# A change to a kernel

A Trainium2 kernel in raw Bass. Each change is traced through the code before it is run; then its result is given, and at the end why.

## The inputs

From the reference program:

~~~python
D_MODEL = 1024
BATCH = 1
SEQ = 256
DEPTH = 1
GRID_W = 64
CTX_LEN = 256
RMS_EPS = 1e-6
SHORT_CONV = 3
D_HYENA = 512
HYENA_ORDER = 2
HYENA_EMB_BANDS = 16
HYENA_EMB_DIM = 1 + 2 * HYENA_EMB_BANDS
HYENA_FILTER_HIDDEN = 64
HYENA_DECAY_TARGET = 1e-2
HYENA_MIN_DECAY = math.log(HYENA_DECAY_TARGET) / 1.5
HYENA_MAX_DECAY = math.log(HYENA_DECAY_TARGET) / 0.3
MLSTM_HEADS = 4
MLSTM_HEAD_DIM = 128
D_MLSTM = MLSTM_HEADS * MLSTM_HEAD_DIM
MLSTM_CHUNK = 128
N_BRANCHES = 2
HY_COLS = (HYENA_ORDER + 1) * D_HYENA
ML_COLS = 4 * D_MLSTM
GATE_COLS = 4 * MLSTM_HEADS
MERGE_COLS = N_BRANCHES * D_MODEL
ML_START = HY_COLS
GATE_START = ML_START + ML_COLS
MERGE_START = GATE_START + GATE_COLS
D_IN_PROJ = MERGE_START + MERGE_COLS
N_EXPERTS = 16
EC_CAPACITY_FACTOR = 2
D_FF_EXPERT = 2 * D_MODEL
DEPTH_2 = 2
HEAD_DIM = 64
ATTN_GROUPS = ((128, 1), (512, 4), (2048, 16))
N_GROUPS = len(ATTN_GROUPS)
HEADS_PER_GROUP = 6
N_ATTN_HEADS = N_GROUPS * HEADS_PER_GROUP
def setup_inputs(seed=0):
    out = dict(first_inputs(seed))
    for name, value in second_inputs(seed + 1).items():
        if name != "x":
            out[name + "_2"] = value
    return out
def setup_inputs(seed=0):
    import zlib
    import numpy as np
    out = dict(_drawn_inputs(seed))
    spreads = {}
    factors = {'b_ada': 3.164,
     'norm_mix_g': 8.0,
     'norm_ffn_g': 38.953,
     'hy_f_b1': 8.0,
     'hy_f_w2': 2.803,
     'hy_f_b2': 7.081,
     'hy_f_w3': 2.897,
     'ml_norm_g': 64.0,
     'rel_bias_2': 8.0,
     'b_in_2': 8.0,
     'ctx': 8.0,
     'c_ctx': 8.0,
     'b_in': 4.856,
     'ml_conv': 8.0,
     'w_branch_ml': 2.889,
     'final_norm_g': 2.704}
    for name, (base, spread) in spreads.items():
        noise = np.random.default_rng([zlib.crc32(name.encode()), seed]).standard_normal(out[name].shape)
        drawn = base * np.exp(spread * noise) if base else spread * noise
        out[name] = __import__('jax').numpy.asarray(drawn.astype(out[name].dtype))
    for name, factor in factors.items():
        out[name] = (out[name] * factor).astype(out[name].dtype)
    return out
~~~

## The kernel

This version passes the check below. Parts that the changes do not touch are left out, as marked.

~~~python
from contextlib import ExitStack
import numpy as np
import concourse.bass as bass
from concourse import mybir
F32 = mybir.dt.float32
F32R = mybir.dt.float32r
ACT = mybir.ActivationFunctionType
ALU = mybir.AluOpType
AX = mybir.AxisListType
P = 128
T = 256
D = 1024
# ... lines 13 to 28 left out
BIG = 1e4
# ... lines 30 to 49 left out
    def add(self, name, n, engines="V"):
# ... lines 51 to 202 left out
def kernel_program(nc, a, k, out):
    U = plan_units()
    with ExitStack() as ctx:
        def sb(name, cols, rows=P):
            return ctx.enter_context(nc.sbuf_tensor(name + "_sb", [rows, cols], F32))
        def sem(name):
            return ctx.enter_context(nc.semaphore(name))
        bank = [ctx.enter_context(nc.psum_tensor(f"bank{i}", [P, 512], F32)) for i in range(8)]
        arena_r = {}
        with ExitStack() as places:
            def part_tensor(name, cols):
                return places.enter_context(nc.sbuf_tensor(name + "_parts", [P, cols], F32R))
            ring_r, hT_r, hT_low, at = part_tensor("ring", RING * SLOT), part_tensor("hT", KD * T), part_tensor("hT_low", KD * T), 0
            for off, size in PART_PLACES:
                if off > at:
                    part_tensor(f"no{off}", off - at)
                arena_r[off] = part_tensor(f"arena{off}", size)
                at = off + size
        ring = sb("ring", RING * SLOT)
        hT = sb("hT", KD * T)
        hT_2 = sb("hT_2", KD * T)
        arena = sb("arena", ARENA)
        x = sb("x", 2 * D)
        ident = sb("ident", P)
        colA = sb("colA", P)
# ... lines 228 to 233 stand in the diff
            n = int(np.prod(dims))
            v = arena[:, off:off + n]
            if len(dims) == 2:
                return v.rearrange("p (a b) -> p a b", a=dims[0])
            if len(dims) == 3:
                return v.rearrange("p (a b c) -> p a b c", a=dims[0], b=dims[1])
            if len(dims) == 4:
                return v.rearrange("p (a b c d) -> p a b c d", a=dims[0], b=dims[1], c=dims[2])
            return v
        def parts(off, k):
            base = max(o for o in arena_r if o <= off)
            return arena_r[base][:, off - base:off - base + k * T].rearrange("p (k t) -> p k t", k=k)
        x3 = x[:].rearrange("p (t d) -> p t d", t=2)
        hT3 = hT[:].rearrange("p (k t) -> p k t", k=KD)
        ones = sb("ones", P)
        filtK = region(0, 2, 2, 2, 512)
        filt = region(4096, 2, 2, 2, 512)
        gates = region(4096, 16, T)
        adarows = [region(at, 4, 512) for at in (8192, 13312, 13312)]
        zhy = region(8192, 12, T)
        win = region(10240, 2, 512)
        w3 = region(11264, 2048)
# ... lines 256 to 271 left out
        tri = region(23592, 2, 2, T)
# ... lines 273 to 332 left out
        hTp = tuple(v.rearrange("p k t -> p (k t)").rearrange("p (k s t) -> p k s t", k=KD // 2, s=2)
                    for v in (hT_r[:].rearrange("p (k t) -> p k t", k=KD), parts(26752, KD)))
        yaTp = (parts(23936, 3), parts(23168, 3))
        ybTp = tuple(v.rearrange("p k t -> p (k t)").rearrange("p (k s t) -> p k s t", k=8, s=2)
                     for v in (parts(4608, 16), parts(11520, 16)))
        mergedp = (parts(0, 8), parts(8704, 8))
        hFp = (parts(0, NF), parts(NF * T, NF))
        hx_pair = (hT_r[:].rearrange("p (k t) -> p k t", k=KD), hT_low[:].rearrange("p (k t) -> p k t", k=KD))
        modulated = region(17424, KD, T)
        hc_pair = (parts(15376, KD), parts(17424, KD))
        z_pair = (parts(9216, 4), parts(10240, 4))
        yb_pair = (parts(13312, 4), parts(27688, 4))
        merged_pair = (parts(0, KD), parts(2048, KD))
        wg_pair = tuple(wg_parts[:, KD * 16 * i:KD * 16 * (i + 1)].rearrange("p (k c) -> p k c", k=KD) for i in range(2))
        gT = arena[0:16, 7680:8192]
        distmask = arena[0:AH, 21536:21920]
        relbuf = distmask
        onehot = arena[0:32, 21920:22304]
        rel_bias = arena[0:32, 22304:22322]
        skipb = arena[0:1, 22336:23360]
        adacol = sb("adacol", 96)
        adaT = adacol[:].rearrange("p (j s) -> p j s", s=2)
        gcol = sb("gcol", 32)
        rows = arena[0:4, 4096:4096 + 3136]
        gl = sb("gl", 64 + 32 + 32)
        cst = sb("cst", 8)
        mcols = sb("mcols", 48 + 16)
        w_gate = sb("w_gate", KD * 16)
        b_rows = sb("b_rows", 512 + 16)
        pT = (tuple(arena[:, 22016 + 384 * i:22400 + 384 * i] for i in range(3)),
              (hT_2[:, 1152:1536], hT_2[:, 1536:1920], b_rows[:, 0:384]))
        inv_diag = sm[:, 128:640].rearrange("p (n t q) -> p n t q", n=2, t=2)
        soft = (sm[:, 56:64], sm[:, 112:120])
        dftw = sb("dftw", 2)
        selsum = sb("selsum", 2)
        sel4 = sb("sel4", 512, 4)
        fb = sb("fb", 2, 64)
        def rw(i):
            return rows[0:4, i * 512:(i + 1) * 512]
# ... lines 372 to 377 stand in the diff
        pack_ac_loads = [
            (colA[0:108], a["pack_a"]),
            (colC[0:66].rearrange("p (l c) -> p l c", l=2), a["pack_c"].rearrange("l p c -> p l c")),
        ]
        sin1_loads = [(emb[0:33], k["emb"]), (w1s[0:33], a["hy_f_w1"][0]), (fb[:, 0:1], a["hy_f_b1"].rearrange("a b -> b a"))]
        sin2_loads = [(w2s[0:64], a["hy_f_w2"][0]), (fb[:, 1:2], a["hy_f_b2"].rearrange("a b -> b a"))]
        table_loads = [
            (dft.rearrange("p a b c -> p (a b c)"), k["dft"]), (dftw[:], k["dftw"]),
        ]
        small_loads = [(distmask, k["distmask"]), (onehot, k["onehot"]), (rel_bias, a["rel_bias_2"])]
        late_loads = [
            (selsum[:], k["selsum"]),
            (tri.rearrange("p a b c -> p (a b c)"), k["tri"]), (sel4[:], k["sel4"]),
            (w_gate[:].rearrange("p (k c) -> p k c", k=KD),
             a["w_in"][0].rearrange("(k p) c -> p k c", p=P)[:, :, GATE0:MERGE0]),
            (b_rows[:, 0:512], spread_row(a["b_in"], ML0 + 1024, 512)),
            (b_rows[:, 512:528], spread_row(a["b_in"], GATE0, 16)),
        ]
        names = """x_landed ctx_landed pack_b_landed pack_ac_landed tables_landed sin1_landed sin2_landed w3_landed
            win_landed skip_landed small_landed late_landed x_high x_split c_high c_split out_landed pre_hi pre_lo wg_split yb_split z_split ctx_var ctx_sqrt cst_set x_norm ctx_norm filt_sum sin_arg1
            sin_arg2 sin1_ready sin2_ready silu_c cols_ready conv_done qk_ready vaug_ones lf_ready
            m_ready softplus_arg softplus_l w_row_arg w_row inter_arg inter_rows w_arg w_exp hm_ready
            y_spec z_folded half_dft_landed merged_ready bc_diag dve_step act_step var_ready sqrt_ready unit_done freed_act
            freed_dve rel_saved rel_ready moe_landed xn2_ready x1_ready aff_ready rank_ready sel_ready
# ... lines 402 to 408 stand in the diff
        half_landed = [sem(f"half{i}_landed") for i in range(RING)]
        def w_cols(w, c0, width):
            v = w.rearrange("(k p) c -> p k c", p=P)[:, :, c0:c0 + width]
            h = v.shape[1] // 2
            return [((0, h * width), v[:, 0:h]), ((h * width, (v.shape[1] - h) * width), v[:, h:])]
        def w_rows(w, r0, nk):
            v = w[r0:r0 + nk * P].rearrange("(k p) c -> p k c", p=P)
            h = (nk + 1) // 2
            return [((0, h * D), v[:, 0:h]), ((h * D, (nk - h) * D), v[:, h:])]
        w_in, w_ada = a["w_in"][0], a["w_ada"][0]
        slots = []
        S_ADA = {}
        def ada_slot(batch, i):
            S_ADA[batch, i] = len(slots)
            slots.append((w_cols(w_ada, 512 * (4 * batch + i), 512), U.at(f"ada{batch}.{i}")))
        split_slots = []
        def split_slot(v, unit, i):
            h = v.shape[1] // 2
            size = h * v.shape[2]
            split_slots.append(len(slots))
            slots.append(([((0, size), v[:, 0:h]), ((size, size), v[:, h:])], U.at(unit, i)))
        def by_k(w):
            return w.rearrange("(k p) c -> p k c", p=P)
# ... lines 432 to 482 left out
        def add_half(key, src, unit, part=False):
# ... lines 484 to 486 left out
            halves.append((src, tuple(src.shape[1:]), unit, n_part if part else None))
# ... lines 488 to 531 left out
        def half(n, t=ring):
            o, (kk, c) = ((N_POST + n) % RING) * SLOT, halves[n][1]
            return tuple(t[:, b:b + kk * c].rearrange("p (k c) -> p k c", k=kk) for b in (o, o + HALF))
# ... lines 535 to 561 left out
        block = ctx.enter_context(nc.Block())
        @block.sync
        def _(sp):
            def load(n, parts):
                for (off, size), src in parts:
# ... lines 567 to 571 left out
            def expert_load(e, c, place=None, halved=False):
# ... lines 573 to 575 left out
                if halved:
                    dst = expert_slot(place, n)
                    sp.dma_start(dst[:, 0:n // 2], src[:, 0:n // 2]).then_inc(expert_landed[place % XRING], 16)
                    sp.dma_start(dst[:, n // 2:n], src[:, n // 2:n]).then_inc(s["last_half_landed"], 16)
                    return
                sp.dma_start(expert_slot(place, n), src).then_inc(expert_landed[place % XRING], 16)
            sp.dma_start(ident[:], k["ident"]).then_inc(s["pack_b_landed"], 16)
            sp.dma_start(colB[0:80], a["pack_b"]).then_inc(s["pack_b_landed"], 16)
            for n, (parts, last) in enumerate(slots):
                if n >= RING:
# ... lines 586 to 590 left out
                    if n in (RING, RING + 2):
                        sp.wait_ge(s["slab_used"], (n - RING) // 2 + 1)
                    else:
                        sp.wait_ge(s["unit_done"], slots[n - RING][1] + 1)
                if n == S_KC:
                    (off, size), src = parts[0]
                    dst = ring[:, (n % RING) * SLOT + off:(n % RING) * SLOT + off + size]
                    sp.dma_start(dst.rearrange("p (k c) -> p k c", k=src.shape[1]), src).then_inc(s["key_landed"], 16)
                    sp.sem_inc(landed[n % RING], 16)
                load(n, parts[1:] if n == S_KC else parts)
# ... lines 601 to 604 left out
                if n == S_KC:
                    sp.dma_start(ctxn, a["ctx"][0].rearrange("(t p) d -> p t d", p=P)).then_inc(s["ctx_landed"], 16)
            wait_emptied(sp, "hT")
            sp.wait_ge(s["unit_done"], U.at("uf1", 3) + 1)
            def first_load(j, landed, parts=(0, 1)):
                for q in parts:
# ... lines 611 to 637 left out
            for n, (src, _, _, _) in enumerate(halves):
# ... lines 639 to 645 left out
                for l in range(DEPTH_2):
                    i = n - half_at["va", l] - RING
                    if n == (RING - 1 if l == 0 else half_at["ff", 0] + RING + 3):
                        if l == 0:
                            sp.wait_ge(s["slots_used"], EXPERTS * PER_EXPERT)
                        sp.dma_start(vbias_a, spread_row(a["b_in_2"], l * IN2 + V_A, AH * AD)).then_inc(s["vb_landed"], 16)
# ... lines 652 to 677 left out
        def _(pool):
# ... lines 679 to 689 left out
            for dst, src in late_loads:
                g.dma_start(dst, src).then_inc(s["late_landed"], 16)
            g.memset(vx[:, :, :, 128:129], 1.0)
            g.memset(vc[:, :, :, 128:129], 1.0).then_inc(s["vaug_ones"], 1)
            def low_parts(m0, m1):
                for m in range(m0, m1):
# ... lines 696 to 698 left out
                    for q in range(4):
                        c = slice(512 * q, 512 * q + 512)
                        ins = g.tensor_tensor(low[:, c], raw[:, c], high[:, c].bitcast(F32), ALU.subtract)
# ... lines 702 to 710 left out
            for n in range(len(halves)):
                pool.wait_ge(s["hi_ready"], n + 1)
                low, high = half(n, ring_r)
                if n == 1:
                    for q in range(4):
                        g.tensor_tensor(low[:, q], half(n)[0][:, q], high[:, q].bitcast(F32), ALU.subtract).then_inc(s["first_lo"], 1)
# ... lines 717 to 719 left out
                g.tensor_tensor(low, half(n)[0], high.bitcast(F32), ALU.subtract).then_inc(s["lo_ready"], 1)
        @block.scalar
        def _(act):
            A = nc.scalar
            chain = [0]
            def link(ins):
                chain[0] += 1
                ins.then_inc(s["act_step"], 1)
                act.wait_ge(s["act_step"], chain[0])
# ... lines 729 to 752 left out
            def ada_row(batch, i):
# ... lines 754 to 756 left out
                give(A.copy(adarows[batch][:, i], b[:]))
            root(1, sm[:, 8:10], sm[:, 4:6])
            give(A.copy(adarows[0][:, 1], take("ada0.0")[:]))
            for i in range(4):
                give(A.copy(modulated[:, 2 * i:2 * i + 2].rearrange("p k t -> p (k t)"), take("hx", i)[:]))
# ... lines 762 to 764 left out
            def high_part(n):
# ... lines 766 to 772 left out
                A.copy(part(n, 1), part(n, 0, ring if n < N_PRE else arena)).then_inc(s["pre_hi"], 1)
# ... lines 774 to 785 left out
            for d in range(BY_DVE, KD):
                A.activation(modulated[:, d], modulated[:, d], ACT.Identity, scale=gcol[:, d:d + 1],
                             bias=adaT[:, d, 0:1]).then_inc(s["x_mod_act"], 1)
            act.wait_ge(s["x_mod_act"], KD - BY_DVE)
            act.wait_ge(s["x_mod_dve"], BY_DVE)
            A.copy(hx_pair[0], modulated).then_inc(s["x_high"], 1)
# ... lines 792 to 800 left out
                    for j in range(2):
                        c = C_BIN + tile0 + 2 * i + j
                        ins = A.activation(praw[:, (k + i) % 4, j], b[:, j * T:(j + 1) * T], ACT.Identity,
                                           bias=colA[:, c:c + 1])
                    ins.then_inc(s["freed_act"], 1)
            def silu_conv(k, dst):
                act.wait_ge(s["conv_done"], k + 1)
                A.activation(dst, dst, ACT.Silu).then_inc(s["qk_ready"], 1)
            raw("kx", 2, 16, 0)
            act.wait_ge(s["x_split"], 1)
            modulate("hc", modulated, 8, 1)
            wait_emptied(act, "hc")
            A.copy(hc_pair[0], modulated).then_inc(s["c_high"], 1)
            raw("kc", 2, 16, 2)
            act.wait_ge(s["rel_ready"], 1)
            act.dma_start(rel_table, relbuf.unsqueeze(1).broadcast_to([AH, P, 384])).then_inc(s["rel_saved"], 16)
            high_part(S_V)
            high_part(S_V + 1)
            act.wait_ge(s["tables_landed"], 16 * len(table_loads))
            for i in range(0, 8, 2):
                b = take("filtK", i)
                o, f, q = i // 4, (i // 2) % 2, i % 2
                give(A.activation(filtK[:, o, q, f], b[:], ACT.Identity, scale=dftw[:, f:f + 1]))
# ... lines 824 to 829 stand in the diff
            silu_conv(3, kcT[:, 2:4])
            high_part(S_Q)
            high_part(S_Q + 1)
            raw("q0", 1, 12, 4)
            act.wait_ge(s["softplus_arg"], 1)
            link(A.activation(gl[:, 96:128], gl[:, 96:128], ACT.Exp, scale=-1.0))
            A.activation(gl[:, 96:128], gl[:, 96:128], ACT.Ln, bias=cst[:, 1:2]).then_inc(s["softplus_l"], 1)
            raw("q1", 1, 14, 5)
            ada_row(1, 2)
            high_part(S_HY[0])
            high_part(S_HY[0] + 1)
            silu_conv(4, qT[:, 0:2])
            silu_conv(5, qT[:, 2:4])
            act.wait_ge(s["w_row_arg"], 1)
            for d in range(2):
                ins = A.activation(rw(5)[:, d * T:(d + 1) * T], rw(1)[:, d * T:(d + 1) * T], ACT.Exp,
                                   bias=rsm[:, 2 + d:3 + d])
            ins.then_inc(s["w_row"], 1)
            high_part(S_HY[1])
            raw("hy0", 2, 0, 6)
            high_part(S_HY[1] + 1)
            ada_row(2, 0)
            act.wait_ge(s["inter_arg"], 1)
# ... lines 853 to 862 left out
            for i in range(4):
                b = take("state", i)
                give(A.copy(CA[:, i].rearrange("p d c -> p (d c)"), b[:, 0:258]))
# ... lines 866 to 898 left out
            def turned_rows(o):
# ... lines 900 to 902 left out
                give(A.copy(unat[:, 0], b[:]))
            def spread_copies(name, dst):
                for i in range(2):
                    give(A.copy(dst[:, 512 * i:512 * i + 512], take(name, i)[:]))
# ... lines 907 to 924 left out
            for t in range(2):
                for i in range(2):
                    give(A.copy(hT3[:, 4 * i:4 * i + 4, t * P:(t + 1) * P],
# ... lines 928 to 930 left out
            act.wait_ge(s["soft_arg"], 1)
            A.activation(affn.rearrange("p t e -> p (t e)"), affn.rearrange("p t e -> p (t e)"), ACT.Exp).then_inc(s["aff_exp"], 1)
            def expert(e, last=False):
# ... lines 934 to 938 left out
                A.copy(ysb, bank[0][:, 0:T]).then_inc(s["y_evac"], 1)
# ... lines 940 to 944 left out
            def high_parts(count):
                for n in range(high_made[0], min(count, len(halves))):
                    act.wait_ge(half_landed[n % RING], 16 * (n // RING + 1))
                    A.copy(half(n, ring_r)[1], half(n)[0]).then_inc(s["hi_ready"], 1)
# ... lines 949 to 961 left out
            def set_aside(name, i, c=None):
                high_parts(halves_by(name, 2 * i + 1) + AHEAD)
                for j in range(2):
# ... lines 965 to 967 left out
                    if n >= 3:
                        act.wait_ge(s["folded"], n - 2)
                    A.activation(spare[:, n % 3], bank[u % 8][:, T:2 * T], ACT.Identity,
                                 bias=0.0 if c is None else colC[:, c + j:c + j + 1]).then_inc(s["spared"], 1)
            def take_folded(name, i=0, c=None):
# ... lines 973 to 975 left out
                act.wait_ge(s["folded"], folds[0])
# ... lines 977 to 980 left out
            def high_x(name, t):
                for i in range(2):
                    u = U.at(f"{name}.{t}", i)
                    act.wait_ge(s["unit_done"], u + 1)
                    A.copy(hTp[i][:, :, 0, t * P:(t + 1) * P],
# ... lines 986 to 1000 left out
            for l in range(DEPTH_2):
# ... lines 1002 to 1009 left out
                for j in range(HPG):
# ... lines 1011 to 1019 left out
                    def turned_p():
                        for i in range(3):
                            b = take2(f"pT{l}.{j}", i)
                            give(A.copy(pT[j % 2][i], b[:, 0:384]))
# ... lines 1024 to 1032 left out
                    act.wait_ge(s["sums_inverted"], HPG * l + j + 1)
                    for t in range(2):
                        ins = A.activation(inv_diag[:, j % 2, t], ident[:], ACT.Identity, scale=soft[j % 2][:, 6 + t:7 + t])
                    ins.then_inc(s["diag_ready"], 1)
                for h in range(RH):
                    for t in range(2):
                        give(A.copy(yr[:, t, h * 512:(h + 1) * 512], take(f"ro{l}.{h}", t)[:]))
# ... lines 1040 to 1070 left out
        def _(dve):
            V = nc.vector
            chain = [0]
            def link(ins):
                chain[0] += 1
                ins.then_inc(s["dve_step"], 1)
                dve.wait_ge(s["dve_step"], chain[0])
# ... lines 1078 to 1084 left out
            def tt(o, i0, i1, op=ALU.mult):
                return V.tensor_tensor(o, i0, i1, op)
# ... lines 1087 to 1094 left out
            def sine_arg(b, col, dst, tmp):
# ... lines 1096 to 1098 left out
                link(V.tensor_scalar(tmp, dst, 1 / (2 * np.pi), magic, ALU.mult, ALU.add))
                link(V.tensor_scalar(tmp, tmp, -magic, None, ALU.add))
                link(stt(dst, tmp, -c1, dst, ALU.mult, ALU.add))
                link(stt(dst, tmp, -c2, dst, ALU.mult, ALU.add))
# ... lines 1103 to 1148 left out
            for t in range(2):
                ins = V.tensor_scalar(xn[:, t], x3[:, t], sm[:, 12 + t:13 + t], None, ALU.mult)
# ... lines 1151 to 1155 left out
            give(tt(relbuf, distmask, b[0:AH, 0:384], ALU.subtract))
# ... lines 1157 to 1168 left out
            def make_diag(chunk, dst, signal):
                for d in range(8):
                    ins = V.tensor_scalar(dst[:, d], ident[:], adaT[:, 8 * chunk + d, 0:1], None, ALU.mult)
                ins.then_inc(signal, 1)
            def gains(g0, j, r0, gc):
                link(stt(gcol[:, g0:g0 + 8], adaT[:, r0:r0 + 8, j], 1.0, colA[:, gc:gc + 8], ALU.add, ALU.mult))
# ... lines 1175 to 1182 left out
            for d in range(BY_DVE):
                V.tensor_scalar(modulated[:, d], modulated[:, d], gcol[:, d:d + 1], adaT[:, d, 0:1],
                                ALU.mult, ALU.add).then_inc(s["x_mod_dve"], 1)
# ... lines 1186 to 1188 left out
            def modulate(name, dst3, g0, src, sh0=0):
                for i in range(4):
                    if U.engine[U.at(name, i)] == "V":
                        b = take(name, i)
                        for j in range(2):
                            d = 2 * i + j
                            ins = V.tensor_scalar(dst3[:, d], b[:, j * T:(j + 1) * T], gcol[:, g0 + d:g0 + d + 1],
                                                  adaT[:, sh0 + d, src:src + 1], ALU.mult, ALU.add)
# ... lines 1197 to 1203 left out
            for t in range(2):
                ins = V.tensor_scalar(ctxn[:, t], ctxn[:, t], sm[:, 14 + t:15 + t], None, ALU.mult)
            ins.then_inc(s["ctx_norm"], 1)
            dve.wait_ge(s["x_high"], 1)
            tt(hx_pair[1], modulated, hx_pair[0].bitcast(F32), ALU.subtract).then_inc(s["x_split"], 1)
# ... lines 1209 to 1215 left out
            for t in range(2):
                for o in range(2):
                    link(tt(difference, filt[:, t, o, 0], filt[:, t, o, 1], ALU.subtract))
# ... lines 1219 to 1221 left out
            def conv(k, dst, wc, stride, rows, last_unit):
# ... lines 1223 to 1225 left out
                for j in range(2):
                    link(V.tensor_scalar(dst[:, j], src[:, j], colB[:, wc + stride + j:wc + stride + j + 1], None, ALU.mult))
                for j in range(2):
                    y = dst[:, j].rearrange("p (r l) -> p r l", r=rows)
                    v = src[:, j].rearrange("p (r l) -> p r l", r=rows)
                    link(stt(y[:, :, 1:L], v[:, :, 0:L - 1], colB[:, wc + j:wc + j + 1], y[:, :, 1:L], ALU.mult, ALU.add))
                for j in range(2):
# ... lines 1233 to 1235 left out
                    ins = stt(y[:, :, 0:L - 1], v[:, :, 1:L], colB[:, c:c + 1], y[:, :, 0:L - 1], ALU.mult, ALU.add)
# ... lines 1237 to 1243 left out
            for i in range(1, 8, 2):
                b = take("filtK", i)
                o, f, q = i // 4, (i // 2) % 2, i % 2
                give(V.tensor_scalar(filtK[:, o, q, f], b[:], dftw[:, f:f + 1], None, ALU.mult))
            dve.wait_ge(s["vaug_ones"], 1)
            dve.wait_ge(s["late_landed"], 16 * len(late_loads))
            dve.wait_ge(s["c_high"], 1)
            dve.wait_ge(s["unit_done"], U.at("kc", 1) + 1)
            tt(hc_pair[1], modulated, hc_pair[0].bitcast(F32), ALU.subtract).then_inc(s["c_split"], 1)
            gate_weights = w_gate[:].rearrange("p (k c) -> p k c", k=KD)
            link(V.tensor_copy(wg_pair[0], gate_weights))
            tt(wg_pair[1], gate_weights, wg_pair[0].bitcast(F32), ALU.subtract).then_inc(s["wg_split"], 1)
            for name, dst in (("vx", vx), ("vc", vc)):
                for t in range(2):
                    b = take(name, t)
                    give(tt(dst[:, t, :, 0:128], b[:].rearrange("p (h c) -> p h c", h=4),
                            b_rows[:, 0:512].rearrange("p (h c) -> p h c", h=4), ALU.add))
            give(V.tensor_copy(gT, take("mgT")[0:16, :]))
            b = take("mgate")
            link(tt(gl[:, 0:64].rearrange("p (s c) -> p s c", s=4), b[:, 0:64].rearrange("p (s c) -> p s c", s=4),
                    b_rows[:, 512:528].unsqueeze(1).broadcast_to([P, 4, 16]), ALU.add))
            for d in range(2):
                link(V.tensor_scalar(nlf[:, :, d], G4[:, :, 2 * d + 1], -1.0, 0.0, ALU.mult, ALU.max))
                link(stt(wk[:, :, d], G4[:, :, 2 * d + 1], -1.0, G4[:, :, 2 * d + 1], ALU.mult, ALU.max))
            dve.sem_inc(s["softplus_arg"], 1)
# ... lines 1269 to 1274 stand in the diff
            ada_row(1, 1)
            ada_row(1, 3)
            give(V.tensor_copy(rw(0), take("crow", 0)[0:4, :]))
            give(V.tensor_copy(rw(1), take("crow", 1)[0:4, :]))
            dve.wait_ge(s["freed_dve"], U.count[U.at("crow", 1)])
            link(V.tensor_reduce(rsm[:, 0:2], rw(1).rearrange("p (d t) -> p d t", d=2), AX.X, ALU.max))
            link(V.tensor_scalar(rsm[:, 0:2], rsm[:, 0:2], 0.0, None, ALU.max))
            link(V.tensor_scalar(rsm[:, 2:4], rsm[:, 0:2], -1.0, None, ALU.mult))
            link(tt(rsm[:, 4:5], rsm[:, 0:1], rw(0)[:, T - 1:T], ALU.subtract))
            link(tt(rsm[:, 5:6], rsm[:, 1:2], rw(0)[:, T:T + 1], ALU.subtract))
            dve.sem_inc(s["w_row_arg"], 1)
            give(V.tensor_copy(rw(2), take("xrow", 0)[0:4, :]))
            give(V.tensor_copy(rw(3), take("xrow", 1)[0:4, :]))
            dve.wait_ge(s["freed_dve"], U.count[U.at("xrow", 1)])
            link(V.tensor_tensor_scan(rw(4)[:, 0:T], rw(3)[:, 0:T], rw(3)[:, 0:T], rsm[:, 4:5], ALU.max, ALU.max))
            link(V.tensor_tensor_scan(rw(4)[:, 2 * T - 1:T - 1:-1], rw(3)[:, 2 * T - 1:T - 1:-1],
# ... lines 1291 to 1297 stand in the diff
            link(V.tensor_copy(mcols[:, 48:64], take("wcol")[:, 0:16]))
            dve.sem_inc(s["freed_dve"], 1)
            conv(8, zhy[:, 4:6], D_HYC + 4, 12, 4, U.at("hy1", 0))
            conv(9, zhy[:, 6:8], D_HYC + 6, 12, 4, U.at("hy1", 1))
            ada_row(2, 1)
            for i in range(2):
                b = take("kcn", i)
                for d in range(2):
                    w0 = 48 + (d * 2 + i) * 4
                    ins = tt(kw[:, d, i].rearrange("p (h c) -> p h c", h=4), b[:].rearrange("p (h c) -> p h c", h=4),
                             mcols[:, w0:w0 + 4].unsqueeze(2).broadcast_to([P, 4, P]))
                give(ins)
            for first, sums in ((0, folded_z), (4, folded_x)):
                late = zhy[:, first:first + 4, P:T]
                early = zhy[:, first:first + 4, P - 1::-1]
                link(tt(sums, late, early, ALU.add))
                tt(late, late, early, ALU.subtract).then_inc(s["z_folded"], 1)
            conv(10, zhy[:, 8:10], D_HYC + 8, 12, 4, U.at("hy2", 0))
            conv(11, zhy[:, 10:12], D_HYC + 10, 12, 4, U.at("hy2", 1))
            dve.wait_ge(s["unit_done"], U.at("state", 3) + 1)
            make_diag(2, diag, s["bc_diag"])
            ada_row(2, 3)
            ada_columns(2)
# ... lines 1321 to 1323 left out
            link(V.tensor_scalar(mcols[:, 16:32], mcols[:, 16:32], float(DH) ** -0.5, None, ALU.mult))
            dve.sem_inc(s["cols_ready"], 1)
            dve.sem_inc(s["freed_dve"], 1)
            def w_distance(h):
# ... lines 1328 to 1332 left out
                for d in range(2):
                    for i in range(2):
                        c = (d * 2 + i) * 4 + h
                        ins = stt(W[:, h % 2, 2 * d + i], b[:, d * T:(d + 1) * T], mcols[:, c:c + 1], tri[:, d, i],
                                  ALU.subtract, ALU.max)
# ... lines 1338 to 1342 left out
            for h in range(HEADS):
# ... lines 1344 to 1346 left out
                for d in range(2):
                    wd = W[:, h % 2, 2 * d:2 * d + 2].rearrange("p i t -> p (i t)")
                    ins = stt(wd, b[:], float(DH) ** -0.5, wd, ALU.mult, ALU.mult)
# ... lines 1350 to 1354 left out
            def spectrum(o):
# ... lines 1356 to 1359 left out
                if o:
                    wait_emptied(dve, "hT")
                    link(V.tensor_copy(yb_pair[0], YB))
                    tt(yb_pair[1], YB, yb_pair[0].bitcast(F32), ALU.subtract).then_inc(s["yb_split"], 1)
                    dve.wait_ge(s["unit_done"], U.at("yo0", 1) + 1)
                for f in range(2):
# ... lines 1366 to 1371 left out
                    give(tt(Y[:, 0, f], bc_, Utmp[:, 1], ALU.subtract))
# ... lines 1373 to 1379 left out
            link(stt(dn, den, -1.0, den, ALU.mult, ALU.max))
# ... lines 1381 to 1391 left out
            link(V.tensor_scalar(sm[:, 32:40], sm[:, 32:40], 1.0 / DH, EPS, ALU.mult, ALU.add))
# ... lines 1393 to 1407 left out
            for i in range(2):
                b = take("hT", i)
                for j in range(2):
                    h = 2 * i + j
                    ins = stt(YB[:, h], b[:, j * T:(j + 1) * T], colB[:, D_MLG + h:D_MLG + h + 1], oT[:, h], ALU.mult, ALU.mult)
# ... lines 1413 to 1421 left out
            for i in range(2):
# ... lines 1423 to 1432 left out
                link(tt(b[:, :, 1], b[:, :, 1], terms[:, :, 1], ALU.subtract))
                V.tensor_copy(high[:, :, P:T], b[:, :, 0])
                link(V.tensor_copy(high[:, :, P - 1::-1], b[:, :, 1]))
                tt(low[:, :, P:T], b[:, :, 0], high[:, :, P:T].bitcast(F32), ALU.subtract)
                tt(low[:, :, P - 1::-1], b[:, :, 1], high[:, :, P - 1::-1].bitcast(F32), ALU.subtract).then_inc(s["z_split"], 1)
# ... lines 1438 to 1441 left out
            for c in range(4):
# ... lines 1443 to 1447 left out
                tt(low, b, high.bitcast(F32), ALU.subtract).then_inc(s["merged_ready"], 1)
# ... lines 1449 to 1452 left out
            dve.sem_inc(s["router_scaled"], 1)
# ... lines 1454 to 1477 left out
            for t in range(2):
                ins = stt(affn[:, t], b[:, t * 16:(t + 1) * 16], sm[:, 12 + t:13 + t], shift_row, ALU.mult, ALU.add)
# ... lines 1480 to 1482 left out
            link(tt(affn, affn, sm[:, 24:26].unsqueeze(2).broadcast_to([P, 2, 16]), ALU.subtract))
            dve.sem_inc(s["soft_arg"], 1)
            dve.wait_ge(s["aff_exp"], 1)
# ... lines 1486 to 1491 left out
            def select(e):
                tt(aff1, affT, ident[0:16, bass.ds(e, 1)].broadcast_to([16, T])).then_inc(s["row_masked"], 1)
                dve.wait_ge(s["row_spread"], e + 1)
                row = bank[3][:, T:2 * T]
                for t in range(2):
                    own = affn[:, t, bass.ds(e, 1)]
                    V.tensor_scalar(rjunk[0][:, t], row, own, 0.0, ALU.is_gt, ALU.add, accum_out=rank[:, 0, t:t + 1])
                    ins = V.scalar_tensor_tensor(rjunk[1][:, t], row, own, ltmask[:, t], ALU.is_equal, ALU.mult,
# ... lines 1500 to 1504 left out
                for t in range(2):
                    ins = V.tensor_scalar(sel[:, t], iota, rank[:, 0, t:t + 1], sm[:, 12 + t:13 + t], ALU.is_equal, ALU.mult)
# ... lines 1507 to 1516 left out
            def gated_selection(e):
                dve.wait_ge(s["sel_ready"], e + 1)
                for t in range(2):
                    ins = V.tensor_scalar(sgs[:, t].rearrange("p (g c) -> p g c", g=4),
                                          iota.unsqueeze(1).broadcast_to([P, 4, CAP]),
                                          rank[:, 0, t:t + 1], affn[:, t, bass.ds(e, 1)], ALU.is_equal, ALU.mult)
# ... lines 1523 to 1529 left out
            def expert(e, last=False):
# ... lines 1531 to 1535 left out
                dve.wait_ge(s["sg_turned"], e + 1)
# ... lines 1537 to 1539 left out
                dve.wait_ge(s["hT_turned"], e + 1)
# ... lines 1541 to 1572 left out
            def result_stats(t, i):
# ... lines 1574 to 1579 left out
                link(V.tensor_scalar(sm[:, 4 + t:5 + t], mv[:, 0:1], mv[:, 0:1], mv[:, 1:2], ALU.mult, ALU.add))
                dve.sem_inc(s["var_ready"], 1)
            def result_norm(t):
                inv_root(4 + t, sm[:, 4 + t:5 + t], sm[:, 8 + t:9 + t], sm[:, 12 + t:13 + t])
                for b, c in result(t):
                    ins = stt(x3[:, t, c], b, sm[:, 12 + t:13 + t], fnorm[:, c], ALU.mult, ALU.mult)
# ... lines 1586 to 1595 left out
            def layer_norm(name, order, w, landed_sem, landed_count, signal, signalled, turned=None, n0=0):
                held = {}
                def summed(i):
                    c, t = order[i]
                    b = held[c, t] = take(name, i) if i < 3 else take(f"{name}.last")
                    link(stt(b[:], x3[:, t, 512 * c:512 * c + 512], ALPHA, b[:], ALU.mult, ALU.add))
                    return V.bn_stats(bn[:, t, c], b[:])
                def normed(t, ins):
# ... lines 1604 to 1610 left out
                    for c in range(2):
                        b = held[c, t][:]
                        ins = stt(b, b, sm[:, 24 + 2 * t:25 + 2 * t], w[:, 0, 512 * c:512 * c + 512], ALU.subtract, ALU.mult)
                    link(ins)
                    inv_root(nroot[0], sm[:, 25 + 2 * t:26 + 2 * t], sm[:, 8 + t:9 + t], sm[:, 16 + t:17 + t])
                    for c in range(2):
                        ins = stt(x3[:, t, 512 * c:512 * c + 512], held[c, t][:], sm[:, 16 + t:17 + t],
                                  w[:, 1, 512 * c:512 * c + 512], ALU.mult, ALU.add)
# ... lines 1619 to 1636 left out
            def low_x(name, t, n0):
                for i in range(2):
# ... lines 1639 to 1641 left out
                    give(tt(lo, b, hi.bitcast(F32), ALU.subtract))
            def split(pair, i, b):
                link(V.tensor_copy(flat(pair[0], i), b[:]))
                give(tt(flat(pair[1], i), b[:], flat(pair[0], i).bitcast(F32), ALU.subtract))
            def fold(name, i, outs=None):
                b = bank[U.at(name, 2 * i) % 8]
                for j in range(2):
                    n, v = folds[0], bank[U.at(name, 2 * i + j) % 8]
                    folds[0] += 1
                    dve.wait_ge(s["spared"], n + 1)
                    dst = outs[:, j] if outs is not None else b[:, j * T:(j + 1) * T]
                    tt(dst, v[:, 0:T], spare[:, n % 3], ALU.add).then_inc(s["folded"], 1)
                dve.wait_ge(s["folded"], folds[0])
# ... lines 1655 to 1659 left out
            for l in range(DEPTH_2):
# ... lines 1661 to 1665 left out
                dve.wait_ge(s["vb_landed"], 16 * (l + 1))
# ... lines 1667 to 1676 left out
                def attention_out(p):
# ... lines 1678 to 1683 left out
                    give(tt(yaTp[1][:, p], y, yaTp[0][:, p].bitcast(F32), ALU.subtract))
                relg = relB.rearrange("p (g j) t -> p g j t", g=NG)
                def rotated(j, i):
# ... lines 1687 to 1693 left out
                    tt(qkr[:, 2 * hh], rm1[:, 0], b2[:, 1], ALU.subtract)
                    give(tt(qkr[:, 2 * hh + 1], b2[:, 0], rm1[:, 1], ALU.add))
                def masked_scores(j):
# ... lines 1697 to 1702 left out
                    for i in range(6):
                        b, n, sc = take(f"score{l}.{j // 2}", i), j + i % 2, score[i % 2]
                        c1 = sc[:, 3:9].rearrange("p (g k) t -> p g (k t)", g=NG)
                        if i < 2:
                            give(stt(sc[:, 0:3], b[:, 0:384].rearrange("p (g t) -> p g t", g=3), scale, relg[:, :, n, P:T], ALU.mult, ALU.add))
                        elif i < 4:
                            give(stt(c1[:, 0:2], b[:].rearrange("p (g t) -> p g t", g=2), scale, relg[:, 0:2, n], ALU.mult, ALU.add))
                        else:
                            give(stt(c1[:, 2], b[:, 0:T], scale, relg[:, 2, n], ALU.mult, ALU.add))
# ... lines 1712 to 1715 left out
                def invert_sums(j):
                    dve.wait_ge(s["exp_done"], HPG * l + j + 1)
                    v = soft[j % 2]
                    V.reciprocal(v[:, 6:8], v[:, 4:6]).then_inc(s["sums_inverted"], 1)
# ... lines 1720 to 1756 left out
                for n in range(8):
# ... lines 1758 to 1763 left out
                    link(V.tensor_scalar(v, v, sm[:, 24 + 2 * n:25 + 2 * n], sm[:, 16 + n:17 + n], ALU.subtract, ALU.mult))
                    if t == 1:
                        dve.sem_inc(s["yr_ready"], 1)
                for c in range(8):
# ... lines 1768 to 1775 left out
                    give(tt(lo, b3, hi.bitcast(F32), ALU.subtract))
# ... lines 1777 to 1780 left out
                for i in range(4):
# ... lines 1782 to 1787 left out
                    split(mergedp, i, b)
# ... lines 1789 to 1796 left out
                for i in range(2, NF // 2):
                    fold(f"ffg{l}.{i}", 0)
                    dve.sem_inc(s["freed_dve"], 1)
                    if i == 2:
                        for c in range(2):
                            split(hFp, c, take(f"hnT{l}", c))
# ... lines 1803 to 1805 left out
                    split(hFp, i, b)
# ... lines 1807 to 1811 left out
        def _(pe):
# ... lines 1813 to 1821 left out
            def mm(o, l, r, first=True, last=True):
                return M.matmul(o, l, r, start=first, stop=last)
            def tr(o, i):
                return M.transpose(o, i, ident[:])
# ... lines 1826 to 1902 left out
            def keep_clock(b, n):
                for i in range(n):
                    mm(b[:, 0:P], ident[:], ident[:])
            pe.wait_ge(s["pack_b_landed"], 32)
            b = open_unit("pack_b")
            close(M.transpose(b[:, 0:80], colB[0:80, :], ident[0:80, 0:80]))
# ... lines 1909 to 1913 left out
            M.transpose(b[:, 0:108], colA[0:108, :], ident[0:108, 0:108])
            M.transpose(b[:, P:P + 66], colC[0:66, 0:P], ident[0:66, 0:66])
            close(M.transpose(b[:, 2 * P:2 * P + 66], colC[0:66, P:2 * P], ident[0:66, 0:66]))
# ... lines 1917 to 1923 left out
            def ada_slab(b, i):
                arrived(pe, i)
                w = slot(i, 2, 2048)
                for q in range(2):
                    for g in range(4):
                        ins = mm(b[32 * g:32 * g + 32, :], sTad[:, 2 * i + q], w[:, q, 512 * g:512 * g + 512],
                                 (i % 2, q) == (0, 0), (i % 2, q) == (1, 1))
                        if i % 2 == 0 and (q, g) == (1, 3):
                            ins.then_inc(s["slab_used"], 1)
# ... lines 1933 to 1973 left out
            pe.wait_ge(s["key_landed"], 16)
# ... lines 1975 to 1979 left out
            for q0 in (0, 4):
                if q0:
                    arrived(pe, S_KC)
                for i in range(2):
                    for q in range(q0, q0 + 4):
                        if i == 0:
                            pe.wait_ge(s["x_mod_dve"], q + 1) if q < BY_DVE else pe.wait_ge(s["x_mod_act"], q - BY_DVE + 1)
# ... lines 1987 to 2001 left out
                close(ins)
            ada_product(1, 0)
            for name, pair, made in (("vx", hx_pair, "x_split"), ("vc", hc_pair, "c_split")):
                pe.wait_ge(s[made], 1)
                for t in range(2):
                    split_N(name, t, S_V, pair, t)
            pe.wait_ge(s["wg_split"], 1)
            b = open_unit("mgT")
            for i, pair in enumerate((hx_pair, hc_pair)):
                for q in range(KD):
                    o = b[0:16, i * T:(i + 1) * T]
                    mm(o, wg_pair[0][:, q], pair[0][:, q], q == 0, False)
                    mm(o, wg_pair[0][:, q], pair[1][:, q], False, False)
                    ins = mm(o, wg_pair[1][:, q], pair[0][:, q], False, q == KD - 1)
            close(ins)
            split_T("q0", 0, S_Q, hx_pair)
            wait_emptied(pe, "mgT")
            pe.wait_ge(s["late_landed"], 16 * len(late_loads))
            b = open_unit("mgate")
            for i in range(4):
                ins = M.transpose(b[:, 16 * i:16 * i + 16], gT[:, i * P:(i + 1) * P], ident[0:16, 0:16])
            close(ins)
# ... lines 2024 to 2043 stand in the diff
            ada_product(2, 0)
            pe.wait_ge(s["w_row"], 1)
            b = open_unit("wcol")
            for d in range(2):
                for t in range(2):
                    c = (d * 2 + t) * 4
                    ins = mm(b[:, c:c + 4], rw(5)[:, d * T + t * P:d * T + (t + 1) * P], ident[0:4, 0:4])
            close(ins)
            slots_T(S_HY[1], "hy1", hx_pair)
            ada_product(2, 1)
            pe.wait_ge(s["qk_ready"], 4)
            wait_emptied(pe, "wcol")
            for t in range(2):
                b = open_unit("kcn", t)
                for h in range(4):
                    ins = tr(b[:, h * P:(h + 1) * P], kcT[:, h, t * P:(t + 1) * P])
                close(ins)
            slots_T(S_HY[2], "hy2", hx_pair)
            ada_product(2, 2)
            wait_emptied(pe, "kcn")
            wait_emptied(pe, "vc")
            for h in range(4):
# ... lines 2066 to 2075 left out
            for kind, r in enumerate((3, 0, 2)):
                for d in range(2):
                    for t in range(2):
                        c = kind * 16 + (d * 2 + t) * 4
                        ins = mm(b[:, c:c + 4], rw(r)[:, d * T + t * P:d * T + (t + 1) * P], ident[0:4, 0:4])
# ... lines 2081 to 2165 left out
            def hold_clock(n):
                for i in range(n):
                    mm(bank[7][:, 0:P], ident[:], ident[:])
# ... lines 2169 to 2185 left out
            pe.wait_ge(s["router_scaled"], 1)
# ... lines 2187 to 2219 left out
            def expert(e, pair, second, last=False):
                def slot_of(c, n):
# ... lines 2222 to 2232 left out
                    return tuple(w[:, q] for q in range(n))
# ... lines 2234 to 2249 left out
                ins.then_inc(s["sg_turned"], 1)
# ... lines 2251 to 2253 left out
                ins.then_inc(s["hT_turned"], 1)
# ... lines 2255 to 2257 left out
                for r in range(4):
                    w = slot_of(8 + r, 4)
                    for c in range(4):
                        if last and (r, c) == (3, 2):
                            keep_clock(bank[5], 4)
                            pe.wait_ge(s["last_half_landed"], 16)
# ... lines 2264 to 2269 left out
                    if last and r == 1:
                        pe.wait_ge(s["sgT_evac"], e + 1)
                        pe.wait_ge(s["x_summed"], 1)
                        for g in range(4):
                            mm(bank[result_bank[g]][:, 0:T], ident[:], x3[:, 0, g * T:(g + 1) * T], True, False)
                        for h in range(2):
                            mm(bank[6 + h][:], ident[:], x3[:, 1, 512 * h:512 * h + 512], True, False)
# ... lines 2277 to 2315 left out
            def both(pair, *at):
                return tuple(v[at] for v in pair)
# ... lines 2318 to 2384 left out
            for l in range(DEPTH_2):
# ... lines 2386 to 2393 left out
                def attention(p):
# ... lines 2395 to 2406 left out
                    pe.wait_ge(s["diag_ready"], HPG * l + 2 * p + 2)
# ... lines 2408 to 2549 left out
def constants():
    f = np.float32
    k = {}
    k["ident"] = np.eye(P, dtype=f)
# ... lines 2554 to 2564 left out
    tt = np.linspace(0.0, 1.0, T, dtype=f)[:, None]
# ... lines 2566 to 2571 left out
    k["win"] = win.reshape(2, P, HYC).transpose(1, 0, 2).reshape(P, -1).copy()
    sidx, tidx = np.arange(T)[:, None], np.arange(T)[None, :]
    tri = np.stack([sidx <= tidx, sidx >= tidx]).astype(f)
    k["tri"] = tri.reshape(2, 2, P, T).transpose(2, 0, 1, 3).reshape(P, -1).copy()
# ... lines 2576 to 2595 left out
    k["ltmask"] = (np.arange(T)[None, :] < np.arange(T)[:, None]).astype(f).reshape(2, P, T).transpose(1, 0, 2).reshape(P, -1).copy()
# ... lines 2597 to 2606 left out
_INS = """x c ctx c_ctx w_ada b_ada norm_mix_g norm_ffn_g w_in b_in hy_conv hy_f_w1 hy_f_b1 hy_f_w2 hy_f_b2
    hy_f_w3 hy_skip ml_conv ml_norm_g w_branch_hy w_branch_ml w_out w_router w_exp1 w_exp3 w_exp2 final_norm_g
    rel_bias_2 w_in_2 b_in_2 w_attn_proj_2 w_ret_proj_2 w_out_2 ln1_g_2 ln1_b_2 w_ffn_gate_2 w_ffn_up_2
    w_ffn_down_2 ln2_g_2 ln2_b_2""".split()
# ... lines 2611 to 2642 left out
~~~

## The check

Each version is built for the chip and then run in the instruction-level simulator with its race detector on. The run must end, and the outputs must be finite and agree with the reference within bounds. A version can fail by a data race, a semaphore race, a deadlock, NaN or inf, wrong values, a read of memory that it has not written, or a refusal by the build. The simulator fills memory that was never written with NaN and refuses most reads of bytes that still belong to an earlier tile. The race detector takes semaphore waits and drains, with what follows from them, as order. Queue order serves between TensorE's matmuls and transposes, except in the row-tile case below; on another engine it does not order a compute instruction's write after an earlier compute instruction's read, whatever the distance. It also counts as data races, when nothing orders them, two engines on one PSUM bank and 32-partition quadrant, reads included; two matmuls from different row tiles of one tiling mode into one bank and quadrant; and two Pool instructions in which different Q7 cores both read or both write the same 16 partitions, the cores being counted from each operand's start partition. A wait on an engine's compute instruction covers its earlier compute instructions. Most reads of SBUF or PSUM bytes last written under another tensor's name are refused, padding included.

## Change 1, to the kernel above

~~~diff
--- before.py
+++ after.py
@@ -228,6 +228,8 @@
         colB = sb("colB", P)
         colC = sb("colC", 2 * P)
         sm = sb("sm", 640)
+        ident_r = ctx.enter_context(nc.sbuf_tensor("ident_parts", [P, P], F32R))
+        gate_parts = ctx.enter_context(nc.sbuf_tensor("gate_parts", [P, 2 * 96], F32R))
         wg_parts = ctx.enter_context(nc.sbuf_tensor("wg_parts", [P, 2 * KD * 16], F32R))
         rel_table = nc.dram_tensor("rel_table", (AH, P, 384), F32, kind="Internal").ap()
         def region(off, *dims):
@@ -372,6 +374,10 @@
         rsm = rows[0:4, 3072:3136]
         G4 = gl[:, 0:64].rearrange("p (s k h) -> p s k h", s=4, k=4)
         nlf = gl[:, 64:96].rearrange("p (s d h) -> p s d h", s=4, d=2)
+        gl_pair = (gate_parts[:, 0:96], gate_parts[:, 96:192])
+        G4_pair = tuple(v[:, 0:64].rearrange("p (s k h) -> p s k h", s=4, k=4) for v in gl_pair)
+        nlf_pair = tuple(v[:, 64:96].rearrange("p (s d h) -> p s d h", s=4, d=2) for v in gl_pair)
+        tri_r = parts(23592, 4).rearrange("p (d s) t -> p d s t", d=2)
         wk = gl[:, 96:128].rearrange("p (s d h) -> p s d h", s=4, d=2)
         def spread_row(ap, off, n):
             return bass.AP(ap.tensor, off, [[0, P], [1, n]])
@@ -402,7 +408,7 @@
             row_masked row_spread rows_gathered rows_copied gathered slots_used xg_copied xg_scaled sg_copied hact a_read hT_evac
             sgT_evac y_evac x_summed scat_done acc_done lay_landed vr_landed ln1_landed ln2_landed extra2_landed extra3_landed hi_ready
             lo_ready first_lo x_hi out_saved y_ready exp_done x_done yr_ready sc_ready
-            soft_arg sg_turned hT_turned aff_exp router_scaled x_mod_act x_mod_dve slab_used key_landed sums_inverted vb_landed last_half_landed spared folded diag_ready""".split()
+            soft_arg sg_turned hT_turned aff_exp router_scaled x_mod_act x_mod_dve slab_used key_landed sums_inverted vb_landed last_half_landed spared folded diag_ready tri_rounded""".split()
         s = {n: sem(n) for n in names}
         landed = [sem(f"slot{i}_landed") for i in range(RING)]
         expert_landed = [sem(f"expert{i}_landed") for i in range(XRING)]
@@ -824,6 +830,9 @@
             ada_row(1, 0)
             act.wait_ge(s["unit_done"], U.at("filtK", 7) + 1)
             act.dma_start(arena[:, 24616:25640], k["half_dft"]).then_inc(s["half_dft_landed"], 16)
+            act.wait_ge(s["late_landed"], 16 * len(late_loads))
+            A.copy(ident_r[:], ident[:])
+            A.copy(tri_r.rearrange("p d s t -> p (d s t)"), tri.rearrange("p d s t -> p (d s t)")).then_inc(s["tri_rounded"], 1)
             silu_conv(0, kT[:, 0:2])
             silu_conv(1, kT[:, 2:4])
             silu_conv(2, kcT[:, 0:2])
@@ -1269,6 +1278,8 @@
             dve.sem_inc(s["freed_dve"], 1)
             dve.wait_ge(s["softplus_l"], 1)
             link(tt(gl[:, 64:96], gl[:, 64:96], gl[:, 96:128], ALU.add))
+            link(V.tensor_copy(gl_pair[0], gl[:, 0:96]))
+            link(tt(gl_pair[1], gl[:, 0:96], gl_pair[0].bitcast(F32), ALU.subtract))
             dve.sem_inc(s["lf_ready"], 1)
             conv(4, qT[:, 0:2], D_MLC + 0, 8, 4, U.at("q0"))
             conv(5, qT[:, 2:4], D_MLC + 2, 8, 4, U.at("q1"))
@@ -1291,7 +1302,7 @@
                                       rw(3)[:, 2 * T - 1:T - 1:-1], rsm[:, 5:6], ALU.max, ALU.max))
             link(tt(rw(2), rw(2), rw(4), ALU.subtract))
             dve.sem_inc(s["inter_arg"], 1)
-            link(V.tensor_scalar(tri, tri, -BIG, BIG, ALU.mult, ALU.add))
+            link(V.tensor_scalar(tri, tri_r.bitcast(F32), -BIG, BIG, ALU.mult, ALU.add))
             conv(6, zhy[:, 0:2], D_HYC + 0, 12, 4, U.at("hy0", 0))
             conv(7, zhy[:, 2:4], D_HYC + 2, 12, 4, U.at("hy0", 1))
             ada_columns(1)
@@ -2024,20 +2035,25 @@
             split_T("q1", 0, S_Q + 1, hx_pair)
             for i in range(1, 4):
                 ada_product(1, i)
+            pe.wait_ge(s["tri_rounded"], 1)
             pe.wait_ge(s["lf_ready"], 1)
             for name, i in (("crow", 1), ("xrow", 0)):
                 b = open_unit(name, 0)
                 for d in range(2):
-                    for t in range(2):
-                        ins = mm(b[0:4, d * T:(d + 1) * T], nlf[:, 2 * i + t, d], tri[:, d, t], t == 0, t == 1)
+                    for z in range(2):
+                        for t in range(2):
+                            ins = mm(b[0:4, d * T:(d + 1) * T], nlf_pair[z][:, 2 * i + t, d], tri_r[:, d, t],
+                                     z + t == 0, z + t == 2)
                 close(ins)
                 b = open_unit(name, 1)
                 for d in range(2):
+                    for z in range(2):
+                        for q in range(2):
+                            mm(b[0:4, d * T:(d + 1) * T], nlf_pair[z][:, 2 * i + q, d], tri_r[:, d, q], z + q == 0, False)
                     for t in range(2):
-                        o = b[0:4, d * T + t * P:d * T + (t + 1) * P]
-                        mm(o, G4[:, 2 * i + t, 2 * d], ident[:], True, False)
-                        for q in range(2):
-                            ins = mm(o, nlf[:, 2 * i + q, d], tri[:, d, q, t * P:(t + 1) * P], False, q == 1)
+                        for z in range(2):
+                            ins = mm(b[0:4, d * T + t * P:d * T + (t + 1) * P], G4_pair[z][:, 2 * i + t, 2 * d], ident_r[:],
+                                     False, z + t == 2)
                 close(ins)
             slots_T(S_HY[0], "hy0", hx_pair)
             ada_turn(1)
~~~

### Trace

1. The hunks, in order.
- Allocation: new F32R tensors `ident_r` [128,128] and `gate_parts` [128,192].
- Views: `gl_pair`, `G4_pair`, `nlf_pair` on `gate_parts`; `tri_r = parts(23592, 4)`.
- New semaphore `tri_rounded`.
- ScalarE: waits `late_landed`, copies `ident` to `ident_r`, copies `tri` to `tri_r`, increments `tri_rounded`.
- VectorE: splits `gl[:, 0:96]` into `gl_pair[0]` and `gl_pair[1]` before `lf_ready`.
- VectorE: the `-BIG` mask now reads `tri_r.bitcast(F32)` and writes `tri`.
- TensorE: waits `tri_rounded`; units `crow` and `xrow` are rebuilt from F32R operands with new start and stop flags.

2. Space. The growth is 128·4 + 192·4 = 1280 bytes per partition. `RING`, `SLOT` and `ARENA` are left out, so the total cannot be formed.

3. Where does `tri_r` lie? The `places` stack allocates `ring_r`, `hT_r`, `hT_low` and the arena part tensors, then closes. `ring`, `hT`, `hT_2` and `arena` follow in the same order, so the part tensors alias them. The new tensors come after `arena` and do not move it.
`tri = region(23592, 2, 2, T)` is 1024 columns, 23592 to 24615. `parts(23592, 4)` is 4·256 columns from the same offset. So `tri_r` is the bytes of `tri` under another tensor name, and the ScalarE copy is in place.

4. Does `tri_r` fit inside one part tensor? `parts` picks `base = max(o for o in arena_r if o <= off)` and slices `off - base` to `off - base + 1024`. `yaTp` uses `parts(23936, 3)`, columns 23936 to 24703, and `parts(23168, 3)`, columns 23168 to 23935. `tri_r` straddles 23936. One place from 23168 or below to 24704 or above holds it. Two places split at 23936 would leave only 344 columns. `PART_PLACES` is left out and the diff does not alter it; this stays open.

5. Names, before the copy. The Pool DMA in `late_loads` writes `tri` under the arena name. ScalarE waits `late_landed` ≥ 16·6 = 96, the full count of the six loads, and reads under the arena name. The read is legal. The `half_dft` DMA issued just before writes `arena[:, 24616:25640]`, which starts at the first column after `tri`, so there is no overlap.

6. Names, after the copy. The bytes now carry the part name. The TensorE readers in the diff use `tri_r`. The VectorE mask reads `tri_r.bitcast(F32)` and writes `tri`, which restores the arena name. `w_distance` later reads `tri[:, d, i]` under that name, behind the `link`. No printed line reads `tri` between the copy and the mask. `ident_r` is written by ScalarE before `tri_rounded`, and a wait on an engine's compute instruction covers its earlier compute instructions.

7. Is the mask ordered after the copy and after the TensorE reads? VectorE runs `take("xrow", 1)` before the mask. That unit is the last with `tri_r` operands and is closed after `pe.wait_ge(s["tri_rounded"], 1)`. The body of `take` is left out, but its result is read as a finished bank, and `high_x` shows the matching wait `unit_done ≥ u + 1`. The chain is copy, `tri_rounded`, matmuls, unit done, mask. The in-place elementwise form with identical addresses has no partial overlap.

8. Neighbours on ScalarE. The two copies write different tensors. `ident` was loaded under `pack_b_landed`, which TensorE waits for at 32 before its first unit, and ScalarE has since taken `hx` and `filtK` banks. The next instruction, `silu_conv(0, ...)`, waits on `conv_done` and touches `kT`.

9. Can the new waits close a cycle? `late_landed` depends on Pool DMAs. The Pool lines before them are left out. VectorE already waits for 96 right after its `filtK` takes, the same point in the program at which ScalarE now waits. ScalarE work that VectorE needs by then (`c_high`) is issued earlier. For `tri_rounded`, ScalarE needs, among others, `unit_done ≥ U.at("filtK", 7) + 1` and the loads, and TensorE finishes `filtK` before `mgate` and `crow`. `tri_rounded` has one increment and one wait at 1.

10. The VectorE split. `gl[:, 0:64]` is written by the linked `mgate` add, and `gl[:, 64:96]` by the linked softplus add. The copy and the subtract are both `link`ed, so `dve.sem_inc(s["lf_ready"], 1)` comes after a wait for their completion. All 192 columns of `gate_parts` are written under that name before TensorE passes `lf_ready`. Operands are SBUF, 4-byte, and start at partition 0.

11. Unit 0 by hand. For d=0, output columns 0:256: (z,t) = (0,0) has start, (0,1) and (1,0) accumulate, (1,1) has stop. For d=1, columns 256:512, the same four. The Trainium skill page "PSUM — Partial Sum Buffer" states that a first matmul clears the written-bits of the whole bank on its quadrants and leaves the data. Group d=0 is finished before d=1 starts, so nothing is lost. The sum is (high + low)·`tri`, the former product. For `crow` (i=1) the index `2*i+t` is 2 and 3, within s=4.

12. Unit 1 by hand. For d=0: four matmuls over columns 0:256, with start only at z=q=0. They set the bits on all 256 columns. Then t=0, z=0,1 add `G4_pair[z][:, 2i, 0]` into 0:128, with stop False because z+t is 0 and 1. Then t=1 adds into 128:256, with stop at z=1.
Columns 0:128 never get a stop. The same page states that the last-matmul flag has no observable effect on hardware. For d=1 the start clears the bits after d=0 is complete, and columns 256:512 repeat the pattern with `G4` index 2. The totals equal the old ones: gate term plus both q terms. `close(ins)` is on the last matmul, and matmuls complete in program order.

13. Operand legality and precision. Both operands are F32R and engine-written: ScalarE copies and VectorE ops, with no DMA cast. Stationary is [128,4], moving is [128,256] or [128,128], output is `b[0:4]`, within one bank. The skill records a float32r matmul with M=70 clearing only the quadrants written, so a narrow output exists on the chip. Whether the builder refuses 4 stationary columns, the Trainium skill does not say; the `mgT` unit has 16. `tri` and `ident` hold 0 and 1, exact under rounding, so the mask keeps the values `BIG` and 0. The high and low parts carry the gate values.

14. Weighing. No printed line shows a fault. The open points are build-time ones: the `PART_PLACES` boundary of step 4, the 1280 bytes, and the 4-column F32R operand. The riskiest new access is the in-place rename of `tri`. It is closed by `pe.wait_ge(s["tri_rounded"], 1)` and by the mask reading `tri_r.bitcast(F32)` after `take("xrow", 1)`. The version is expected to pass, with a build refusal as the main alternative.

Verdict before the run: it passes the check (chance of passing: 62 in 100).

### Result

The version passed the check.

## Why change 1 passed

A near version read memory that it had not written, or went out of bounds:

~~~text
RuntimeError: Attempt to read data for sbuf tensor arena_sb (id: 18) accessed memory that's potentially conflicting with
  - arena23168_parts (line 214, 
~~~

From that version to this one:

~~~diff
--- before.py
+++ after.py
@@ -1303,5 +1303,5 @@
             link(tt(rw(2), rw(2), rw(4), ALU.subtract))
             dve.sem_inc(s["inter_arg"], 1)
-            link(V.tensor_scalar(tri, tri, -BIG, BIG, ALU.mult, ALU.add))
+            link(V.tensor_scalar(tri, tri_r.bitcast(F32), -BIG, BIG, ALU.mult, ALU.add))
             conv(6, zhy[:, 0:2], D_HYC + 0, 12, 4, U.at("hy0", 0))
             conv(7, zhy[:, 2:4], D_HYC + 2, 12, 4, U.at("hy0", 1))
~~~

The change puts `tri_r = parts(23592, 4)` on the same 1024 columns as `tri = region(23592, 2, 2, T)`, columns 23592 to 24615. The ScalarE copy `A.copy(tri_r..., tri...)` rewrites those bytes in place, so from then on they are last written under a part tensor's name. The deciding rule comes from the check's description, not from a skill page: most reads of SBUF or PSUM bytes last written under another tensor's name are refused.

The line that keeps it right is `V.tensor_scalar(tri, tri_r.bitcast(F32), -BIG, BIG, ALU.mult, ALU.add)`. It reads under the part name and writes `tri`, which returns the bytes to the arena name for `w_distance`.

The near version kept `V.tensor_scalar(tri, tri, ...)`. Its message reports a read of `arena_sb` in conflict with `arena23168_parts`; `tri` is a view of `arena`, and 23168 is the base that `parts` picks for 23592. The message as shown does not name the instruction, but the mask is the one line that differs from the version that passed, and only in what it reads, so it is the refused reader. The kernel before the change had the same line, protected because the `late_loads` DMA wrote `tri` under the arena name and no copy renamed it. A chip was not run.

The trace in hindsight. The forecast was right. Step 6 decided it: it followed the name of the bytes through the copy and found the mask reading `tri_r.bitcast(F32)`, the risk that the near version's run confirms. 

The pass settles, for the build and simulator, the three doubts of step 14. The name `arena23168_parts` closes step 4: the place starts at 23168 and holds `tri_r`. The 1280 bytes fit, and the 4-column F32R stationary operand builds.

Steps 3 and 4 rested on the unprinted `PART_PLACES` and an inferred aliasing, step 7 on the unprinted body of `take`, step 9 on unprinted Pool lines.

To carry over. When a change rewrites a buffer in place through an aliasing tensor, such as an F32R view of arena columns, list every later reader of those bytes and check that each reads under the name of the last writer.
